# A change to a kernel

A Trainium2 kernel in Tile for eight cores. Each change is traced through the code before it is run; then its result is given, and at the end why.

## The inputs

From the reference program:

~~~python
D_MODEL = 1024
BATCH = 1
SEQ = 4096
DEPTH = 1
CHUNK = 64
Q_BLOCK = 128
FOX_HEADS = 8
FOX_HEAD_DIM = 64
FOX_WIDTH = FOX_HEADS * FOX_HEAD_DIM
RET_HEADS = 4
RET_HEAD_DIM = 128
RET_WIDTH = RET_HEADS * RET_HEAD_DIM
D_MIX = FOX_WIDTH + RET_WIDTH
SPLIT_SIZES = [FOX_WIDTH, FOX_WIDTH, FOX_WIDTH, FOX_WIDTH, FOX_HEADS, RET_WIDTH, RET_WIDTH, RET_WIDTH, RET_WIDTH]
D_IN = sum(SPLIT_SIZES)
ROPE_BASE = 10000.0
NORM_EPS = 1e-6
GN_EPS = 1e-5
kernel_name = "hybrid_fox_retention_block"
_drawn_inputs = setup_float32
def setup_float32(seed: int = 0) -> dict:
    key = jax.random.key(0)
    kx, kg1, kin, kfb, kout, kg2 = jax.random.split(key, 6)
    x = jax.random.normal(kx, (BATCH, SEQ, D_MODEL), jnp.float32)
    pre_norm_gain = 1.0 + 0.02 * jax.random.normal(kg1, (DEPTH, D_MODEL), jnp.float32)
    w_in = jax.random.normal(kin, (DEPTH, D_MODEL, D_IN), jnp.float32) * (D_MODEL ** -0.5)
    fox_forget_bias = jnp.linspace(1.0, 6.0, FOX_HEADS, dtype=jnp.float32)[None, :] + 0.01 * jax.random.normal(kfb, (DEPTH, FOX_HEADS), jnp.float32)
    w_out = jax.random.normal(kout, (DEPTH, D_MIX, D_MODEL), jnp.float32) * (D_MIX ** -0.5)
    post_norm_gain = 1.0 + 0.02 * jax.random.normal(kg2, (DEPTH, D_MODEL), jnp.float32)
    return {"x": x, "pre_norm_gain": pre_norm_gain, "w_in": w_in, "fox_forget_bias": fox_forget_bias, "w_out": w_out, "post_norm_gain": post_norm_gain}
def setup_float32(seed=0):
    import zlib
    import numpy as np
    out = dict(_drawn_inputs(seed))
    spreads = {}
    factors = {}
    for name, (base, spread) in spreads.items():
        noise = np.random.default_rng([zlib.crc32(name.encode()), seed]).standard_normal(out[name].shape)
        drawn = base * np.exp(spread * noise) if base else spread * noise
        out[name] = __import__('jax').numpy.asarray(drawn.astype(out[name].dtype))
    for name, factor in factors.items():
        out[name] = (out[name] * factor).astype(out[name].dtype)
    return out
def setup_inputs():
    return {k: jnp.asarray(v).astype(jnp.bfloat16) for k, v in setup_float32(0).items()}
~~~

## The kernel

This version passes the check below.

~~~python
import numpy as np
import ml_dtypes
import concourse.bass as bass
import concourse.tile as tile
from concourse import mybir
from concourse.libnrt import (
    PhysicalAddress,
    crosses_d2d,
    get_dma_mask_from_physical,
    logical_to_physical_core_id,
)
from concourse.kernels.custom_comms.mesh import (
    tile_mesh_allgather_device,
    tile_mesh_alltoall_device,
)
BF = mybir.dt.bfloat16
F32 = mybir.dt.float32
ACT = mybir.ActivationFunctionType
ALU = mybir.AluOpType
AX = mybir.AxisListType
GROUPS = [list(range(8))]
NP_BF = ml_dtypes.bfloat16
AXES = ("core_a", "core_b", "hbm")
VW = 68
def input_shard_spec():
    return {"x": (None, AXES, None)}
def _tables():
    lg = np.log1p(-np.exp(np.linspace(np.log(1.0 / 32), np.log(1.0 / 512), 4)))
    inv = 1.0 / (10000.0 ** (np.arange(64) / 64.0))
    ang = np.arange(4096)[:, None] * inv[None, :]
    cos, sin = np.cos(ang), np.sin(ang)
    rope = np.stack([cos, -sin, sin], 1).reshape(8, 4, 128, 3, 64).transpose(0, 2, 1, 3, 4)
    rope = np.ascontiguousarray(rope.reshape(8, 128, 768)).astype(NP_BF)
    i = np.arange(128)
    sc = 128.0 ** -0.5
    dec = np.zeros((128, 4, 4, 128))
    for h in range(4):
        for d in range(4):
            m = np.exp(lg[h] * np.abs(128 * d + i[None, :] - i[:, None]))
            if d == 0:
                m = m * ((i[:, None] // 64) <= (i[None, :] // 64))
            dec[:, h, d, :] = m * sc
    dec = dec.reshape(128, 2048).astype(NP_BF)
    loc = np.arange(512)
    qdec = np.exp(lg[:, None] * (loc[None, :] + 1.0))
    qdec = np.broadcast_to(qdec.reshape(1, 2048), (128, 2048)).astype(NP_BF)
    kdec = np.exp(lg[None, None, :] * (511.0 - (np.arange(4)[None, :, None] * 128 + i[:, None, None]))) * sc
    kdec = kdec.reshape(128, 16).astype(np.float32)
    wst = np.zeros((8, 8, 4))
    for r in range(8):
        for s in range(r):
            wst[r, s] = np.exp(lg * 512.0 * (r - 1 - s))
    wst = np.broadcast_to(wst.reshape(8, 1, 32), (8, 128, 32)).astype(np.float32)
    tri = (i[:, None] <= i[None, :]).astype(NP_BF)
    ident = np.eye(128).astype(NP_BF)
    neg = np.where(i[:, None] > i[None, :], -1e30, 0.0).astype(NP_BF)
    ones = np.ones((128, 128)).astype(NP_BF)
    blk = np.zeros((128, 2))
    blk[:64, 0] = 1
    blk[64:, 1] = 1
    cst = np.concatenate([tri, ident, neg, ones, blk.astype(NP_BF)], axis=1)
    return rope, dec, np.ascontiguousarray(qdec), kdec, np.ascontiguousarray(wst), cst
def kernel(tc, ins, outs):
    nc = tc.nc
    out = outs[0]
    rope_np, dec_np, qdec_np, kdec_np, wst_np, cst_np = _tables()
    rope_d = nc.inline_tensor(rope_np, name="ropetab")
    dec_d = nc.inline_tensor(dec_np, name="dectab")
    qdec_d = nc.inline_tensor(qdec_np, name="qdectab")
    kdec_d = nc.inline_tensor(kdec_np, name="kdectab")
    wst_d = nc.inline_tensor(wst_np, name="wsttab")
    cst_d = nc.inline_tensor(cst_np, name="csttab")
    x = ins["x"][0]
    w_in = ins["w_in"][0].rearrange("(k p) c -> p k c", p=128)
    w_out = ins["w_out"][0].rearrange("(k p) c -> p k c", p=128)
    pid = nc.sync.partition_id()
    from contextlib import ExitStack
    with ExitStack() as es:
        cp = es.enter_context(tc.sbuf_pool(name="const", bufs=1))
        wk = es.enter_context(tc.sbuf_pool(name="work", bufs=2))
        pp = es.enter_context(tc.sbuf_pool(name="pt", bufs=3))
        ps_s = es.enter_context(tc.psum_pool(name="ps_s", bufs=2))
        ps_a = es.enter_context(tc.psum_pool(name="ps_a", bufs=1))
        ps_g = es.enter_context(tc.psum_pool(name="ps_g", bufs=2))
        def T(name, shape, dt=BF, tag="", bufs=None):
            return cp.tile(shape, dt, name=name, tag=tag or name, bufs=bufs)
        xin = T("xin", [128, 4, 1024])
        cst = T("cst", [128, 514])
        g1b = T("g1b", [128, 1024])
        nc.scalar.dma_start(out=cst[:, 0:256], in_=cst_d[:, 0:256])
        for t in range(4):
            nc.sync.dma_start(out=xin[:, t, :], in_=x[t * 128:(t + 1) * 128, :])
        nc.scalar.dma_start(out=g1b[:], in_=ins["pre_norm_gain"][0:1, :].broadcast_to([128, 1024]))
        nc.scalar.dma_start(out=cst[:, 256:514], in_=cst_d[:, 256:514])
        tri, ident, neg, ones = cst[:, 0:128], cst[:, 128:256], cst[:, 256:384], cst[:, 384:512]
        def wload(name, c0, n, eng):
            t = T(name, [128, 8, n], tag="w" if n == 512 else "", bufs=4 if n == 512 else None)
            for k in ((0, 4), (4, 8)) if name == "wfv" else ((0, 8),):
                eng.dma_start(out=t[:, k[0]:k[1]], in_=w_in[:, k[0]:k[1], c0:c0 + n])
            return t
        wfv = wload("wfv", 1024, 512, nc.sync)
        wff = wload("wff", 2048, 8, nc.gpsimd)
        fbb = T("fbb", [128, 8])
        nc.gpsimd.dma_start(out=fbb[:], in_=ins["fox_forget_bias"][0:1, :].broadcast_to([128, 8]))
        wfk = wload("wfk", 512, 512, nc.sync)
        wfq = wload("wfq", 0, 512, nc.sync)
        wrk = wload("wrk", 2568, 512, nc.sync)
        rope = T("rope", [128, 4, 3, 64])
        nc.sync.dma_start(out=rope[:], in_=rope_d[bass.ds(pid, 1)].rearrange("o p (t c d) -> p (o t) c d", t=4, c=3))
        kdec = T("kdec", [128, 4, 4], F32)
        nc.sync.dma_start(out=kdec[:], in_=kdec_d[:, :].rearrange("p (t h) -> p t h", t=4))
        wst = T("wst", [128, 8, 4], F32)
        nc.sync.dma_start(out=wst[:], in_=wst_d[bass.ds(pid, 1)].rearrange("o p (r h) -> p (o r) h", r=8))
        wrv = wload("wrv", 3080, 512, nc.sync)
        wrq = wload("wrq", 2056, 512, nc.sync)
        dec = T("dec", [128, 4, 512])
        nc.sync.dma_start(out=dec[:], in_=dec_d[:, :].rearrange("p (h c) -> p h c", h=4))
        qdec = T("qdec", [128, 4, 512])
        nc.sync.dma_start(out=qdec[:], in_=qdec_d[:, :].rearrange("p (h c) -> p h c", h=4))
        wfz = wload("wfz", 1536, 512, nc.sync)
        wrz = wload("wrz", 3592, 512, nc.sync)
        wo = T("wo", [128, 8, 1024])
        nc.sync.dma_start(out=wo[:], in_=w_out)
        g2b = T("g2b", [128, 1024])
        nc.sync.dma_start(out=g2b[:], in_=ins["post_norm_gain"][0:1, :].broadcast_to([128, 1024]))
        mhalf = T("mhalf", [128, 16], F32)
        nc.vector.memset(mhalf[:], -0.5)
        def rsqrt(o, i, n):
            nc.gpsimd.tensor_tensor(out=o, in0=i, in1=mhalf[:, 0:n], op=ALU.pow)
        ENG = mybir.EngineType
        I32 = mybir.dt.int32
        LIMIT = 60.0
        from collections import deque
        from itertools import chain
        es.enter_context(tc.manual_schedule(engines={ENG.PE, ENG.Activation, ENG.DVE, ENG.Pool}))
        xT = T("xT", [128, 8, 512])
        KT = T("KT", [128, 8, 512])
        QT = T("QT", [128, 8, 512])
        nc.gpsimd.memset(QT[64:128].rearrange("p r c -> p (r c)").bitcast(F32), 0.0)
        v_send = T("v_send", [128, 8, 4, VW], tag="vsz")
        one32 = T("one32", [128, 32], F32)
        nc.vector.memset(one32[:], 1.0)
        pf = ps_a.tile([128, 4, 8], F32, name="acc0")
        warm = T("warm", [128, 1], F32)
        nc.scalar.activation(warm[:], one32[:, 0:1], ACT.Square)
        ring = {"wide": True, "n": 0}
        def gtile(shape, dt=F32):
            ring["n"] += 1
            if ring["wide"] and ring["n"] % 2:
                return ps_s.tile(shape, dt, name="st")
            return ps_g.tile(shape, dt, name="g")
        def proj_mm(p, w, t, ks=range(8)):
            for k in ks:
                nc.tensor.matmul(p[:], lhsT=xT[:, k, t * 128:(t + 1) * 128], rhs=w[:, k, :], start=(k == 0), stop=(k == 7))
        def proj_nat(w, t):
            p = gtile([128, 512], F32)
            proj_mm(p, w, t)
            return p
        def norm_stat(t):
            ssq = wk.tile([128, 1], F32, name="ssq", bufs=4)
            if t != 1:
                sq = wk.tile([128, 1024], BF, name="y")
                nc.scalar.activation(sq[:], xin[:, t, :], ACT.Square, accum_out=ssq[:])
            else:
                sqv = wk.tile([128, 1024], BF, name="y")
                nc.vector.scalar_tensor_tensor(out=sqv[:], in0=xin[:, t, :], scalar=1.0, in1=xin[:, t, :], op0=ALU.mult, op1=ALU.mult, accum_out=ssq[:])
            return ssq
        def norm_rstd(ssq):
            ms = wk.tile([128, 1], F32, name="ms", bufs=4)
            nc.vector.tensor_scalar(ms[:], ssq[:], 1.0 / 1024, 1e-6, op0=ALU.mult, op1=ALU.add)
            rstd = wk.tile([128, 1], F32, name="rstd", bufs=4)
            rsqrt(rstd[:], ms[:], 1)
            return rstd
        def norm_scale(t, rstd):
            xs = wk.tile([128, 1024], BF, name="xs")
            nc.vector.scalar_tensor_tensor(out=xs[:], in0=xin[:, t, :], scalar=rstd[:], in1=g1b[:], op0=ALU.mult, op1=ALU.mult)
            return xs
        def norm_tr(t, xs):
            pt = gtile([128, 8, 128], BF)
            for k in range(8):
                nc.tensor.transpose(pt[:, k, :], xs[:, k * 128:(k + 1) * 128], ident)
            nc.scalar.copy(out=xT[:, :, t * 128:(t + 1) * 128], in_=pt[:])
        def v_tile(t):
            for k in range(8):
                nc.tensor.matmul(pf[:, t, :], lhsT=xT[:, k, t * 128:(t + 1) * 128], rhs=wff[:, k, :], start=(k == 0), stop=(k == 7), skip_group_check=True)
            p = proj_nat(wfv, t)
            nc.vector.tensor_copy(out=v_send[:, :, t, 0:64], in_=p[:].rearrange("p (h d) -> p h d", h=8))
        sqs = [norm_stat(t) for t in (0, 1, 2, 3)]
        rstds = [norm_rstd(q) for q in sqs[:2]]
        xs0 = norm_scale(0, rstds[0])
        xs1 = norm_scale(1, rstds[1])
        rstds += [norm_rstd(q) for q in sqs[2:]]
        norm_tr(0, xs0)
        norm_tr(1, xs1)
        xs2 = norm_scale(2, rstds[2])
        v_tile(0)
        norm_tr(2, xs2)
        xs3 = norm_scale(3, rstds[3])
        norm_tr(3, xs3)
        nc.gpsimd.memset(v_send[:, :, :, 64:VW], 2.0)
        nc.gpsimd.memset(KT[64:128].rearrange("p r c -> p (r c)").bitcast(F32), 0.0)
        nc.gpsimd.memset(KT[64:66, :, :], 1.0)
        for t in range(1, 4):
            v_tile(t)
        fl = T("fl", [128, 4, 8], F32)
        nc.vector.tensor_tensor(out=fl[:], in0=pf[:], in1=fbb[:].unsqueeze(1).broadcast_to([128, 4, 8]), op=ALU.add)
        fa = T("fa", [128, 32], F32)
        flf = fl[:].rearrange("p t h -> p (t h)")
        nc.scalar.activation(fa[:], flf, ACT.Abs)
        fe = T("fe", [128, 32], F32)
        nc.scalar.activation(fe[:], fa[:], ACT.Exp, scale=-1.0)
        fln = T("fln", [128, 32], F32)
        nc.scalar.activation(fln[:], fe[:], ACT.Ln, bias=1.0)
        logf = T("logf", [128, 4, 8], F32)
        nc.vector.scalar_tensor_tensor(out=logf[:].rearrange("p t h -> p (t h)"), in0=flf, scalar=0.0, in1=fln[:], op0=ALU.min, op1=ALU.subtract)
        lf_th = logf[:].rearrange("p t h -> p h t")
        nc.vector.tensor_copy(out=v_send[:, :, :, 65], in_=lf_th)
        nc.vector.tensor_tensor(out=v_send[:, :, :, 66], in0=lf_th, in1=v_send[:, :, :, 65], op=ALU.subtract)
        Vr = T("Vr", [128, 32, VW])
        tile_mesh_alltoall_device(tc, Vr[:].rearrange("p (r t) c -> p r (t c)", r=8), v_send[:].rearrange("p r t c -> p r (t c)"), replica_groups=GROUPS)
        for which, w in ((1, wfk), (0, wfq)):
            qk_send = T(f"qk_send{which}", [64, 8, 512], tag="big", bufs=2)
            for m in range(4):
                p = gtile([128, 512], F32)
                for k in range(8):
                    nc.tensor.matmul(p[:], lhsT=w[:, k, m * 128:(m + 1) * 128], rhs=xT[:, k, :], start=(k == 0), stop=(k == 7))
                sc = 1.0 if which else 0.125
                nc.scalar.activation(qk_send[:, 2 * m, :], p[0:64, :], ACT.Copy, scale=sc)
                nc.vector.tensor_scalar(qk_send[:, 2 * m + 1, :], p[64:128, :], sc, None, op0=ALU.mult)
            tile_mesh_alltoall_device(tc, (KT if which else QT)[0:64], qk_send[:], replica_groups=GROUPS)
        qT = T("qT", [128, 4, 512])
        kT = T("kT", [128, 4, 512])
        kd = T("kd", [128, 4, 512], tag="kdz")
        rv = T("rv", [128, 4, 512])
        def rope_mul(which, t, p):
            pb = wk.tile([128, 4, 2, 64], BF, name="pb", tag="th")
            nc.scalar.copy(out=pb[:].rearrange("p h c d -> p (h c d)"), in_=p[:])
            a = wk.tile([128, 4, 2, 64], BF, name="rota")
            bb = wk.tile([128, 4, 2, 64], BF, name="rotb")
            nc.vector.tensor_tensor(out=a[:].rearrange("p h c d -> p (h c) d"), in0=pb[:].rearrange("p h c d -> p (h c) d"), in1=rope[:, t, 0:1, :].broadcast_to([128, 8, 64]), op=ALU.mult)
            for c in range(2):
                nc.vector.tensor_tensor(out=bb[:, :, c, :], in0=pb[:, :, 1 - c, :], in1=rope[:, t, 1 + c:2 + c, :].broadcast_to([128, 4, 64]), op=ALU.mult)
            rot = wk.tile([128, 512], BF, name="rot")
            nc.vector.tensor_tensor(out=rot[:], in0=a[:].rearrange("p h c d -> p (h c d)"), in1=bb[:].rearrange("p h c d -> p (h c d)"), op=ALU.add)
            if which:
                for h in range(4):
                    nc.vector.tensor_scalar(kd[:, t, h * 128:(h + 1) * 128], rot[:, h * 128:(h + 1) * 128], kdec[:, t, h:h + 1], None, op0=ALU.mult)
            return rot
        def ret_tr(which, t, rot, eng):
            pt = gtile([128, 4, 128], BF)
            for h in range(4):
                nc.tensor.transpose(pt[:, h, :], rot[:, h * 128:(h + 1) * 128], ident)
            dst = (kT if which else qT)[:, :, t * 128:(t + 1) * 128]
            if eng == "act":
                nc.scalar.copy(out=dst, in_=pt[:])
            else:
                nc.vector.tensor_copy(out=dst, in_=pt[:])
        pn = ps_a.tile([128, 3, 32], F32, name="acc0")
        hl = T("hl", [128, 2, 32])
        rows = T("rows", [64, 128])
        negc = T("negc", [128, 32], F32)
        cg = T("cg", [128, 32], F32)
        def c_mm():
            pc = gtile([128, 2, 32], F32)
            for a, m in ((0, tri), (1, ones)):
                for c in (65, 66):
                    nc.tensor.matmul(pc[:, a, :], lhsT=m, rhs=Vr[:, :, c], start=(c == 65), stop=(c == 66), skip_group_check=True)
            cc = T("cc", [128, 2, 32], F32)
            nc.vector.tensor_copy(out=cc[:], in_=pc[:])
            incl = T("incl", [128, 32], F32)
            nc.vector.tensor_tensor_scan(out=incl[:], data0=one32[:], data1=cc[:, 1, :], initial=0.0, op0=ALU.mult, op1=ALU.add)
            nc.vector.tensor_tensor(out=cg[:], in0=incl[:], in1=cc[:, 1, :], op=ALU.subtract)
            nc.vector.tensor_tensor(out=cg[:], in0=cg[:], in1=cc[:, 0, :], op=ALU.add)
            nc.vector.tensor_scalar(negc[:], cg[:], -1.0, None, op0=ALU.mult)
        def qk_prod(r):
            prod = wk.tile([64, 2, 512], BF, name="xs")
            nc.vector.tensor_tensor(out=prod[:], in0=QT[0:64, r:r + 2, :], in1=KT[0:64, r:r + 2, :], op=ALU.mult)
            return prod
        def qk_norm_mm(col, r, prod):
            for i in range(8):
                nc.tensor.matmul(pn[:, col, 4 * r + i:4 * r + i + 1], lhsT=prod[:, i // 4, (i % 4) * 128:(i % 4 + 1) * 128], rhs=ones[0:64, 0:1], start=True, stop=True, skip_group_check=True)
        def r_rows():
            rr = T("rr", [128, 32], F32)
            nc.vector.tensor_tensor(out=rr[:], in0=cg[:], in1=pn[:, 0, :], op=ALU.subtract)
            nc.vector.tensor_copy(out=hl[:, 0, :], in_=rr[:])
            nc.vector.tensor_tensor(out=hl[:, 1, :], in0=rr[:], in1=hl[:, 0, :], op=ALU.subtract)
        def r_put(dst):
            pr = gtile([64, 128], BF)
            nc.tensor.transpose(pr[:], hl[:].rearrange("p a j -> p (a j)"), ident)
            nc.vector.tensor_copy(out=rows[:], in_=pr[:])
            for a in range(2):
                nc.sync.dma_start(
                    out=dst[64 + a:65 + a].rearrange("o r (t i) -> o (r t) i", t=4),
                    in_=rows[32 * a:32 * a + 32, :])
        e_all = T("e_all", [128, 8, 512], tag="w", bufs=4)
        def sq_piece(i):
            src = (KT if i < 4 else QT)[0:64, 2 * (i % 4):2 * (i % 4) + 2, :]
            t = wk.tile([64, 2, 512], BF, name="sqp", tag="y")
            nc.scalar.activation(t[:], src, ACT.Square)
            return t
        def sq_mm(i, t):
            qk_norm_mm(2 if i < 4 else 1, 2 * (i % 4), t)
        prev = None
        sqt = {}
        for t in range(4):
            p = proj_nat(wrk, t)
            if t == 3:
                sq_mm(1, sqt.pop(1))
            rot = rope_mul(1, t, p)
            if t > 1:
                sqt[2 * t - 4] = sq_piece(2 * t - 4)
            if prev is not None:
                ret_tr(1, t - 1, prev, "dve")
            prev = rot
            p = proj_nat(wrv, t)
            if t > 1:
                sq_mm(2 * t - 4, sqt.pop(2 * t - 4))
            nc.scalar.copy(out=rv[:, t, :], in_=p[:])
            if t > 1:
                sqt[2 * t - 3] = sq_piece(2 * t - 3)
        pe = ps_a.tile([128, 4, 128], F32, name="acc1")
        def e_mm():
            for h in range(4):
                for t in range(4):
                    nc.tensor.matmul(pe[:, h, :], lhsT=kd[:, t, h * 128:(h + 1) * 128], rhs=rv[:, t, h * 128:(h + 1) * 128], start=(t == 0), stop=(t == 3), skip_group_check=True)
            e_send = T("e_send", [128, 512])
            nc.scalar.copy(out=e_send[:], in_=pe[:].rearrange("p h d -> p (h d)"))
            tile_mesh_allgather_device(tc, e_all[:], e_send[:], "R p f -> S p R f", replica_groups=GROUPS)
        p = proj_nat(wrq, 0)
        sq_mm(3, sqt.pop(3))
        ret_tr(1, 3, prev, "act")
        e_mm()
        rot = rope_mul(0, 0, p)
        sqt[4], sqt[5] = sq_piece(4), sq_piece(5)
        c_mm()
        pr0 = qk_prod(0)
        pr2 = qk_prod(2)
        p = proj_nat(wrq, 1)
        ret_tr(0, 0, rot, "act")
        sq_mm(4, sqt.pop(4))
        sq_mm(5, sqt.pop(5))
        sqt[6], sqt[7] = sq_piece(6), sq_piece(7)
        qk_norm_mm(0, 0, pr0)
        qk_norm_mm(0, 2, pr2)
        pr4 = qk_prod(4)
        pr6 = qk_prod(6)
        rot = rope_mul(0, 1, p)
        p = proj_nat(wrq, 2)
        qk_norm_mm(0, 4, pr4)
        qk_norm_mm(0, 6, pr6)
        sq_mm(6, sqt.pop(6))
        sq_mm(7, sqt.pop(7))
        r_rows()
        nm = T("nm", [128, 2])
        nc.vector.tensor_reduce(out=nm[:], in_=pn[:, 1:3, :], op=ALU.max, axis=AX.X)
        ret_tr(0, 1, rot, "act")
        rot = rope_mul(0, 2, p)
        r_put(QT)
        p = proj_nat(wrq, 3)
        pm = gtile([1, 2, 128], F32)
        for c in range(2):
            nc.tensor.matmul(pm[:, c, :], lhsT=nm[:, c:c + 1], rhs=ident, start=True, stop=True, skip_group_check=True)
        mm = T("mm", [1, 4], F32)
        nc.vector.tensor_reduce(out=mm[:, 0:2], in_=pm[:], op=ALU.max, axis=AX.X)
        nc.vector.tensor_tensor(out=mm[:, 2:3], in0=mm[:, 0:1], in1=mm[:, 1:2], op=ALU.mult)
        unsafe = T("unsafe", [1, 1], I32)
        nc.vector.tensor_scalar(unsafe[:], mm[:, 2:3], (0.5 * LIMIT) ** 2, None, op0=ALU.is_gt)
        ret_tr(0, 2, rot, "act")
        rot3 = rope_mul(0, 3, p)
        def true_max():
            nc.vector.tensor_copy(out=hl[:, 0, :], in_=negc[:])
            nc.vector.tensor_tensor(out=hl[:, 1, :], in0=negc[:], in1=hl[:, 0, :], op=ALU.subtract)
            r_put(KT)
            nc.vector.memset(QT[64:66], 1.0)
            rr = T("rrm", [128, 32], F32)
            qf, kf = QT[:].rearrange("p r c -> p (r c)"), KT[:].rearrange("p r c -> p (r c)")
            with tc.For_i(0, 8) as r:
                m4 = wk.tile([128, 4], F32, name="m4", bufs=1)
                for t in range(4):
                    n = (t + 1) * 128
                    p = gtile([128, 512], F32)
                    nc.tensor.matmul(p[:, 0:n], lhsT=qf[:, bass.ds(r * 512 + t * 128, 128)], rhs=kf[:, bass.ds(r * 512, n)], start=True, stop=False, skip_group_check=True)
                    nc.tensor.matmul(p[:, n - 128:n], lhsT=neg, rhs=ident, start=False, stop=True, skip_group_check=True)
                    nc.vector.tensor_reduce(out=m4[:, t:t + 1], in_=p[:, 0:n], op=ALU.max, axis=AX.X)
                with tc.For_i(0, r) as rk:
                    x4 = wk.tile([128, 4], F32, name="x4", bufs=1)
                    for t in range(4):
                        p = gtile([128, 512], F32)
                        nc.tensor.matmul(p[:], lhsT=qf[:, bass.ds(r * 512 + t * 128, 128)], rhs=kf[:, bass.ds(rk * 512, 512)], start=True, stop=True)
                        nc.vector.tensor_reduce(out=x4[:, t:t + 1], in_=p[:], op=ALU.max, axis=AX.X)
                    nc.vector.tensor_tensor(out=m4[:], in0=m4[:], in1=x4[:], op=ALU.max)
                nc.vector.tensor_copy(out=rr[:, bass.ds(r * 4, 4)], in_=m4[:])
            nc.vector.tensor_scalar(rr[:], rr[:], -1.0, None, op0=ALU.mult)
            nc.vector.tensor_copy(out=hl[:, 0, :], in_=rr[:])
            nc.vector.tensor_tensor(out=hl[:, 1, :], in0=rr[:], in1=hl[:, 0, :], op=ALU.subtract)
            r_put(QT)
            nc.vector.memset(KT[64:66], 1.0)
        o_recvs = [None] * 4
        def units(b):
            us, room = [], [0, 0]
            for j in range(32):
                rj, tj = divmod(j, 4)
                rm = rj if tj <= b else rj + 1
                if rm > 7:
                    continue
                if rm < 4:
                    us.append([(j, rm, 0)])
                    continue
                n = 8 - rm
                bank = next((k for k in range(2) if room[k] >= n), None)
                if bank is None:
                    us.append([])
                    room, bank = [4, 4], 0
                c0 = 4 * bank + 4 - room[bank]
                us[-1].append((j, rm, c0 - rm))
                room[bank] -= n
            return us
        def attention(b):
            acc0 = ps_a.tile([128, 4, 65], F32, name="acc0")
            acc1 = ps_a.tile([128, 4, 65], F32, name="acc1")
            accs = (acc0, acc1)
            pend = []
            def av(unit, P):
                for j, rm, sh in unit:
                    for r in range(rm, 8):
                        c0 = (r + sh) * 128
                        nc.tensor.matmul(accs[r // 4][:, r % 4, :], lhsT=P[:, c0:c0 + 128], rhs=Vr[:, j, 0:65], start=(j == 0 and r % 4 == 0), stop=(j == 4 * r + b), skip_group_check=True)
            def qk(unit):
                st = ps_s.tile([128, 1024], F32, name="st")
                P = pp.tile([128, 1024], BF, name="P")
                for j, rm, sh in unit:
                    rj, tj = divmod(j, 4)
                    lhs = KT[:, rj, tj * 128:(tj + 1) * 128]
                    for hf in range(2):
                        r0, r1 = max(rm, 4 * hf), 4 * hf + 4
                        if r0 >= r1:
                            continue
                        diag = tj == b and r0 <= rj < r1
                        nc.tensor.matmul(st[:, (r0 + sh) * 128:(r1 + sh) * 128], lhsT=lhs, rhs=QT[:, r0:r1, b * 128:(b + 1) * 128], start=True, stop=not diag, skip_group_check=True)
                        if diag:
                            nc.tensor.matmul(st[:, (rj + sh) * 128:(rj + sh + 1) * 128], lhsT=ident, rhs=neg, start=False, stop=True, skip_group_check=True)
                for j, rm, sh in unit:
                    c0, c1 = (rm + sh) * 128, (8 + sh) * 128
                    nc.scalar.activation(P[:, c0:c1], st[:, c0:c1], ACT.Exp, bias=negc[:, j:j + 1])
                return P
            for u in units(b):
                P = qk(u)
                pend.append((u, P))
                if len(pend) > 2:
                    av(*pend.pop(0))
                n = sum(8 - rm for _, rm, _ in u)
                yield n * 102, n * 107 + 60 * len(u)
            for i, a in enumerate(pend):
                yield 600, 1000
                av(*a)
            o_send = wk.tile([128, 8, 64], BF, name="o_send")
            for hf in range(2):
                rec = wk.tile([128, 4], F32, name="rec")
                nc.vector.reciprocal(rec[:], accs[hf][:, :, 64])
                nc.vector.tensor_tensor(out=o_send[:, 4 * hf:4 * hf + 4, :], in0=accs[hf][:, :, 0:64], in1=rec[:].unsqueeze(2).broadcast_to([128, 4, 64]), op=ALU.mult)
            o_recv = T(f"o_recv{b}", [128, 8, 64])
            tile_mesh_alltoall_device(tc, o_recv[:], o_send[:], replica_groups=GROUPS)
            o_recvs[b] = o_recv
        szr = T("szr", [128, 4, 512], tag="kdz")
        szf = T("szf", [128, 4, 512], tag="vsz")
        mixT = T("mixT", [128, 8, 512], tag="w", bufs=4)
        scd = T("scd", [128, 4, 1280], tag="p12")
        soff = (0, 512, 896, 1152)
        qg = T("qg", [128, 4, 512])
        ew = e_all
        def gate(w, g, t):
            p = gtile([128, 512], F32)
            for k in (0, 2, 4):
                proj_mm(p, w, t, range(k, k + 2))
                yield ("mid", 525)
            proj_mm(p, w, t, range(6, 8))
            th = wk.tile([128, 512], BF, name="th", tag="th")
            nc.scalar.activation(th[:], p[:], ACT.Tanh, scale=0.5)
            nc.vector.scalar_tensor_tensor(out=g[:, t, :], in0=th[:], scalar=1.0, in1=p[:], op0=ALU.add, op1=ALU.mult)
            yield 525
        def to_mixT(src, e0, t):
            pt = gtile([128, 4, 128], BF)
            for h in range(4):
                nc.tensor.transpose(pt[:, h, :], src[:, h * 128:(h + 1) * 128], ident)
            nc.vector.tensor_copy(out=mixT[:, e0:e0 + 4, t * 128:(t + 1) * 128], in_=pt[:])
        def ret_out(t, res):
            p = gtile([128, 4, 128], F32)
            for h in range(4):
                for a in range(t + 1):
                    nc.tensor.matmul(p[:, h, :], lhsT=scd[:, h, soff[a] + (t - a) * 128:soff[a] + (t - a + 1) * 128], rhs=rv[:, a, h * 128:(h + 1) * 128], start=(a == 0), stop=False, skip_group_check=True)
                nc.tensor.matmul(p[:, h, :], lhsT=qg[:, h, t * 128:(t + 1) * 128], rhs=ew[:, 0, h * 128:(h + 1) * 128], start=False, stop=True, skip_group_check=True)
                if h < 3:
                    yield ("mid", (t + 2) * 66)
            oret = wk.tile([128, 4, 128], F32, name="oret")
            nc.vector.tensor_copy(out=oret[:], in_=p[:])
            yield (t + 2) * 66
            st6 = wk.tile([128, 4, 6], F32, name="st6")
            mv = wk.tile([128, 4, 2], F32, name="mv")
            for h in range(4):
                nc.vector.bn_stats(st6[:, h, :], oret[:, h, :])
            for h in range(4):
                nc.vector.bn_aggr(mv[:, h, :], st6[:, h, :])
            ve = wk.tile([128, 4], F32, name="ve")
            nc.vector.tensor_scalar(ve[:], mv[:, :, 1], 4.0, 4e-5, op0=ALU.mult, op1=ALU.add)
            rs = wk.tile([128, 4], F32, name="rs")
            rsqrt(rs[:], ve[:], 4)
            yield ("lag", 2500)
            on = wk.tile([128, 512], BF, name="on")
            for h in range(4):
                nc.vector.tensor_scalar(on[:, h * 128:(h + 1) * 128], oret[:, h, :], mv[:, h, 0:1], rs[:, h:h + 1], op0=ALU.subtract, op1=ALU.mult)
            mr = wk.tile([128, 512], BF, name="mr")
            nc.vector.tensor_tensor(out=mr[:], in0=on[:], in1=szr[:, t, :], op=ALU.mult)
            res.append(mr)
            yield 0
        ov = out[0].rearrange("(r t p) d -> t p r d", r=8, t=4)
        def gather_y(t, y, s):
            w = s.stop - s.start
            y_all = T("y_all", [128, 7, w], tag="big", bufs=2)
            with tc.collective(replica_groups=GROUPS, shared_outs=[y_all[:]], sems=2, alternate_barrier_sems=True) as cc:
                for arm in tc.SwitchCoreId([ENG.Pool, ENG.SP], n=128):
                    rank = arm.logical % 8
                    base = arm.logical - rank
                    phys = [logical_to_physical_core_id(base + r, arm.node_id_4) for r in range(8)]
                    adr = [PhysicalAddress.from_phys(p, node_id=arm.node_id_4) for p in phys]
                    mask = [get_dma_mask_from_physical(p, phys[0]) for p in phys]
                    far = [int(crosses_d2d(a.pnc, adr[0].pnc)) for a in adr]
                    if rank == 0:
                        nc.sync.dma_start(out=ov[t][:, 0, s], in_=y[:, s])
                        cc.wait_entry_barrier(synchronizes=[y_all[:]])
                        for grp in range(2):
                            cores = [r for r in range(1, 8) if far[r] == grp]
                            if not cores:
                                continue
                            runs = []
                            for r in cores:
                                if runs and runs[-1][1] == r:
                                    runs[-1][1] = r + 1
                                else:
                                    runs.append([r, r + 1])
                            cc.wait_inc(cc.sems[grp], sum(bin(mask[r]).count("1") for r in cores), acquire=[y_all[:, a - 1:e - 1] for a, e in runs])
                            for a, e in runs:
                                nc.sync.dma_start(out=ov[t][:, a:e, s], in_=y_all[:, a - 1:e - 1])
                    else:
                        cc.remote_dma(y_all[:, rank - 1, :], y[:, s], remote_sem=cc.sems[far[rank]], pid=adr[0].pnc, routing_id=adr[0].rid, dma_engine_mask=mask[rank])
        def out_tile(t):
            last = t == 3
            mf = wk.tile([128, 512], BF, name="mf", bufs=1)
            p0 = [gtile([128, 512], F32) for _ in range(2)] if last else None
            def half(p, n, es):
                for e in es:
                    nc.tensor.matmul(p[:], lhsT=mixT[:, e, t * 128:(t + 1) * 128], rhs=wo[:, e, n * 512:(n + 1) * 512], start=(e == 4), stop=(e == 3))
            if last:
                for n in range(2):
                    half(p0[n], n, (4, 5, 6, 7))
            nc.vector.tensor_tensor(out=mf[:], in0=o_recvs[t][:].rearrange("p h d -> p (h d)"), in1=szf[:, t, :], op=ALU.mult)
            if not last:
                yield ("lag", 2000)
            to_mixT(mf, 0, t)
            yield ("lag", 260 if last else 1500)
            ph = []
            ss2 = wk.tile([128, 2], F32, name="ss2")
            y = wk.tile([128, 1024], BF, name="y")
            for n in range(2):
                if last:
                    p = p0[n]
                else:
                    p = gtile([128, 512], F32)
                    for es in ((4, 5), (6, 7), (0, 1)):
                        half(p, n, es)
                        yield ("mid", 525)
                half(p, n, (0, 1, 2, 3) if last else (2, 3))
                s = slice(n * 512, (n + 1) * 512)
                nc.scalar.activation(y[:, s], p[:], ACT.Square, accum_out=ss2[:, n:n + 1])
                yt = wk.tile([128, 512], F32, name="yt")
                nc.vector.tensor_tensor(out=yt[:], in0=p[:], in1=g2b[:, s], op=ALU.mult)
                ph.append(yt)
                yield 525
            ms = wk.tile([128, 1], F32, name="ms", bufs=4)
            nc.vector.tensor_tensor(out=ms[:], in0=ss2[:, 0:1], in1=ss2[:, 1:2], op=ALU.add)
            nc.vector.tensor_scalar(ms[:], ms[:], 1.0 / 1024, 1e-6, op0=ALU.mult, op1=ALU.add)
            rstd = wk.tile([128, 1], F32, name="rstd", bufs=4)
            rsqrt(rstd[:], ms[:], 1)
            if not last:
                yield ("lag", 2500)
            for n in range(2):
                s = slice(n * 512, (n + 1) * 512)
                nc.vector.scalar_tensor_tensor(out=y[:, s], in0=ph[n][:], scalar=rstd[:], in1=xin[:, t, s], op0=ALU.mult, op1=ALU.add)
                if last:
                    gather_y(t, y, s)
            if not last:
                gather_y(t, y, slice(0, 1024))
        def scores():
            for h in range(4):
                nc.vector.tensor_tensor(out=qg[:, h], in0=qT[:, h], in1=qdec[:, h], op=ALU.mult)
                for a in range(4):
                    n = (4 - a) * 128
                    p = gtile([128, 512], F32)
                    nc.tensor.matmul(p[:, 0:n], lhsT=kT[:, h, a * 128:(a + 1) * 128], rhs=qT[:, h, a * 128:512], start=True, stop=True)
                    nc.vector.tensor_tensor(out=scd[:, h, soff[a]:soff[a] + n], in0=p[:, 0:n], in1=dec[:, h, 0:n], op=ALU.mult)
                    yield n / 1.95
        def state_in():
            for c in range(4):
                r2 = slice(2 * c, 2 * c + 2)
                nc.gpsimd.tensor_tensor(out=ew[:, r2].rearrange("p r (h d) -> p (r h) d", h=4), in0=e_all[:, r2].rearrange("p r (h d) -> p (r h) d", h=4), in1=wst[:, r2].rearrange("p r h -> p (r h)").unsqueeze(2).broadcast_to([128, 8, 128]), op=ALU.mult)
            for n in (4, 2, 1):
                nc.gpsimd.tensor_tensor(out=ew[:, 0:n, :], in0=ew[:, 0:n, :], in1=ew[:, n:2 * n, :], op=ALU.add)
        def weave(main, side):
            for d in main:
                yield d if isinstance(d, tuple) else ("mid", d)
                e = next(side, None)
                if e is not None:
                    yield ("mid", e)
            yield from side
        sched = {"now": 0.0, "budget": 0.0, "mid": None, "mixed": set()}
        main, ready = deque(), []
        def ret_task(t):
            mr = []
            yield from ret_out(t, mr)
            yield ("lag", 3500)
            to_mixT(mr[0], 4, t)
            sched["mixed"].add(t)
            yield 260
        def first_tr():
            ret_tr(0, 3, rot3, "dve")
            yield 260
        main.extend([
            gate(wrz, szr, 0),
            gate(wfz, szf, 0),
            first_tr(),
            weave(chain(gate(wrz, szr, 1), gate(wfz, szf, 1), gate(wrz, szr, 2)), scores()),
            ret_task(0),
            gate(wfz, szf, 2),
            ret_task(1),
            gate(wrz, szr, 3),
            ret_task(2),
            gate(wfz, szf, 3),
            ret_task(3),
        ])
        def pick():
            if sched["mid"]:
                return sched["mid"]
            for i, (at, task) in enumerate(ready):
                if at <= sched["now"]:
                    return ready.pop(i)[1]
            return main.popleft() if main else None
        def pump(drain=False):
            while sched["budget"] > 0 or drain:
                task = pick()
                if task is None:
                    if drain and ready:
                        sched["now"] = min(at for at, _ in ready)
                        continue
                    return
                d = next(task, None)
                sched["mid"] = None
                if d is None:
                    continue
                kind, ns = d if isinstance(d, tuple) else ("go", d)
                if kind == "lag":
                    ready.append((sched["now"] + ns, task))
                    continue
                sched["budget"] -= ns
                sched["now"] += ns
                if kind == "mid":
                    sched["mid"] = task
                else:
                    main.appendleft(task)
        RATIO = 0.55
        state_in()
        sched["budget"] = 4400.0
        pump()
        with tc.If(nc.values_load(unsafe[0:1, 0:1], min_val=0, max_val=1) > 0):
            true_max()
        ring["wide"] = False
        sent = {}
        for b in range(4):
            for pe_ns, act_ns in attention(b):
                fill = max(RATIO * pe_ns, act_ns - pe_ns)
                for t in [t for t, at in sent.items() if sched["now"] - at > 17000 and t in sched["mixed"]]:
                    del sent[t]
                    ready.insert(0, (0.0, out_tile(t)))
                sched["budget"] += fill
                sched["now"] += pe_ns
                pump()
            if b < 3:
                sent[b] = sched["now"]
        ring["wide"] = True
        for t in list(sent):
            ready.append((0.0, out_tile(t)))
        pump(drain=True)
        for _ in out_tile(3):
            pass
~~~

## The check

Each version is built for the chip and then run in the instruction-level simulator with its race detector on. The run must end, and the outputs must be finite and agree with the reference within bounds. A version can fail by a data race, a semaphore race, a deadlock, NaN or inf, wrong values, a read of memory that it has not written, or a refusal by the build. The simulator fills memory that was never written with NaN and refuses most reads of bytes that still belong to an earlier tile. Tile gives a tile its slot at its first write; tiles of one tag take their slots in the order in which the code first writes them, while other ready work may be reordered; a deadlock over slots is found when the kernel is built. The race detector takes semaphore waits and drains, with what follows from them, as order. Queue order serves between TensorE's matmuls and transposes, except in the row-tile case below; on another engine it does not order a compute instruction's write after an earlier compute instruction's read, whatever the distance. It also counts as data races, when nothing orders them, two engines on one PSUM bank and 32-partition quadrant, reads included; two matmuls from different row tiles of one tiling mode into one bank and quadrant; and two Pool instructions in which different Q7 cores both read or both write the same 16 partitions, the cores being counted from each operand's start partition. A wait on an engine's compute instruction covers its earlier compute instructions. Most reads of SBUF or PSUM bytes last written under another tensor's name are refused, padding included.

## Change 1, to the kernel above

~~~diff
--- before.py
+++ after.py
@@ -232,9 +232,11 @@
         kT = T("kT", [128, 4, 512])
         kd = T("kd", [128, 4, 512], tag="kdz")
         rv = T("rv", [128, 4, 512])
-        def rope_mul(which, t, p):
-            pb = wk.tile([128, 4, 2, 64], BF, name="pb", tag="th")
+        def rope_in(p):
+            pb = wk.tile([128, 4, 2, 64], BF, name="pb", tag="on")
             nc.scalar.copy(out=pb[:].rearrange("p h c d -> p (h c d)"), in_=p[:])
+            return pb
+        def rope_mul(which, t, pb):
             a = wk.tile([128, 4, 2, 64], BF, name="rota")
             bb = wk.tile([128, 4, 2, 64], BF, name="rotb")
             nc.vector.tensor_tensor(out=a[:].rearrange("p h c d -> p (h c) d"), in0=pb[:].rearrange("p h c d -> p (h c) d"), in1=rope[:, t, 0:1, :].broadcast_to([128, 8, 64]), op=ALU.mult)
@@ -306,7 +308,7 @@
             p = proj_nat(wrk, t)
             if t == 3:
                 sq_mm(1, sqt.pop(1))
-            rot = rope_mul(1, t, p)
+            rot = rope_mul(1, t, rope_in(p))
             if t > 1:
                 sqt[2 * t - 4] = sq_piece(2 * t - 4)
             if prev is not None:
@@ -330,7 +332,7 @@
         sq_mm(3, sqt.pop(3))
         ret_tr(1, 3, prev, "act")
         e_mm()
-        rot = rope_mul(0, 0, p)
+        rot = rope_mul(0, 0, rope_in(p))
         sqt[4], sqt[5] = sq_piece(4), sq_piece(5)
         c_mm()
         pr0 = qk_prod(0)
@@ -344,7 +346,7 @@
         qk_norm_mm(0, 2, pr2)
         pr4 = qk_prod(4)
         pr6 = qk_prod(6)
-        rot = rope_mul(0, 1, p)
+        rot = rope_mul(0, 1, rope_in(p))
         p = proj_nat(wrq, 2)
         qk_norm_mm(0, 4, pr4)
         qk_norm_mm(0, 6, pr6)
@@ -354,9 +356,9 @@
         nm = T("nm", [128, 2])
         nc.vector.tensor_reduce(out=nm[:], in_=pn[:, 1:3, :], op=ALU.max, axis=AX.X)
         ret_tr(0, 1, rot, "act")
-        rot = rope_mul(0, 2, p)
+        pb2 = rope_in(p)
+        p = proj_nat(wrq, 3)
         r_put(QT)
-        p = proj_nat(wrq, 3)
         pm = gtile([1, 2, 128], F32)
         for c in range(2):
             nc.tensor.matmul(pm[:, c, :], lhsT=nm[:, c:c + 1], rhs=ident, start=True, stop=True, skip_group_check=True)
@@ -365,8 +367,7 @@
         nc.vector.tensor_tensor(out=mm[:, 2:3], in0=mm[:, 0:1], in1=mm[:, 1:2], op=ALU.mult)
         unsafe = T("unsafe", [1, 1], I32)
         nc.vector.tensor_scalar(unsafe[:], mm[:, 2:3], (0.5 * LIMIT) ** 2, None, op0=ALU.is_gt)
-        ret_tr(0, 2, rot, "act")
-        rot3 = rope_mul(0, 3, p)
+        pb3 = rope_in(p)
         def true_max():
             nc.vector.tensor_copy(out=hl[:, 0, :], in_=negc[:])
             nc.vector.tensor_tensor(out=hl[:, 1, :], in0=negc[:], in1=hl[:, 0, :], op=ALU.subtract)
@@ -611,7 +612,7 @@
                 if e is not None:
                     yield ("mid", e)
             yield from side
-        sched = {"now": 0.0, "budget": 0.0, "mid": None, "mixed": set()}
+        sched = {"now": 0.0, "budget": 0.0, "mid": None, "out": False, "mixed": set()}
         main, ready = deque(), []
         def ret_task(t):
             mr = []
@@ -620,13 +621,19 @@
             to_mixT(mr[0], 4, t)
             sched["mixed"].add(t)
             yield 260
-        def first_tr():
-            ret_tr(0, 3, rot3, "dve")
+        def out_task(t):
+            sched["out"] = True
+            yield from out_tile(t)
+            sched["out"] = False
+        def late_tr(t, pb):
+            rot = rope_mul(0, t, pb)
+            yield ("lag", 2500)
+            ret_tr(0, t, rot, "dve")
             yield 260
         main.extend([
-            gate(wrz, szr, 0),
+            late_tr(2, pb2),
+            late_tr(3, pb3),
             gate(wfz, szf, 0),
-            first_tr(),
             weave(chain(gate(wrz, szr, 1), gate(wfz, szf, 1), gate(wrz, szr, 2)), scores()),
             ret_task(0),
             gate(wfz, szf, 2),
@@ -667,8 +674,8 @@
                     main.appendleft(task)
         RATIO = 0.55
         state_in()
-        sched["budget"] = 4400.0
-        pump()
+        for _ in gate(wrz, szr, 0):
+            pass
         with tc.If(nc.values_load(unsafe[0:1, 0:1], min_val=0, max_val=1) > 0):
             true_max()
         ring["wide"] = False
@@ -676,17 +683,19 @@
         for b in range(4):
             for pe_ns, act_ns in attention(b):
                 fill = max(RATIO * pe_ns, act_ns - pe_ns)
-                for t in [t for t, at in sent.items() if sched["now"] - at > 17000 and t in sched["mixed"]]:
+                t = min(sent, default=None)
+                if t is not None and sched["now"] - sent[t] > 17000 and t in sched["mixed"] and not sched["out"]:
                     del sent[t]
-                    ready.insert(0, (0.0, out_tile(t)))
+                    ready.insert(0, (0.0, out_task(t)))
                 sched["budget"] += fill
                 sched["now"] += pe_ns
                 pump()
             if b < 3:
                 sent[b] = sched["now"]
         ring["wide"] = True
+        pump(drain=True)
         for t in list(sent):
-            ready.append((0.0, out_tile(t)))
-        pump(drain=True)
+            ready.append((0.0, out_task(t)))
+            pump(drain=True)
         for _ in out_tile(3):
             pass
~~~

### Trace

1. Hunks in diff order.
 - `rope_mul` is split. `rope_in(p)` makes `pb` under tag "on" (was "th"), written by ScalarE from PSUM; `rope_mul(which, t, pb)` keeps the DVE part.
 - Calls for wrk and for wrq tiles 0 and 1 become `rope_mul(.., rope_in(p))`.
 - wrq tile 2: only `pb2 = rope_in(p)`. `proj_nat(wrq, 3)` moves ahead of `r_put(QT)`. `ret_tr(0, 2, ..)` leaves; `pb3 = rope_in(p)` replaces `rot3`.
 - `sched` gains "out". `out_task` and `late_tr` replace `first_tr`, and `gate(wrz, szr, 0)` leaves `main`.
 - Instead of a 4400 budget and `pump()`, gate(wrz, szr, 0) runs to its end before the If.
 - Out tiles start one at a time by `min(sent)`. The tail drains first, then drains once per remaining tile.

2. Tag "on". `ret_out` has `on = wk.tile([128, 512], BF, name="on")`, 1024 bytes a partition in 2 slots. `pb` is [128,4,2,64] bf16, also 1024 bytes, so space does not change and "th" simply loses a user. First writes in code order: pb for wrk 0..3, pb for wrq 0 and 1, pb2, pb3, then `on` of ret_task(0). pb2 needs the slot of wrq 0's pb, whose DVE readers (`a`, `bb`) are written well before. pb3 needs wrq 1's pb, read by `rope_mul(0, 1, ..)` before r_rows. Could `on` of ret_task(0) be written while pb2 and pb3 still wait for readers that come later in DVE order? That turns on where late_tr runs; step 5 decides it.

3. PSUM ring around the moved projection. Consecutive gtile calls alternate between ps_s and ps_g. Naming the parity of p2 (wrq 2) X: p2 is X, the pt of ret_tr(0,1) is Y, p3 is X, pr of r_put is Y, pm is X, gate(wrz,0)'s p is Y. p3 stays live across pr and pm. pm takes the X slot of p2, which `pb2 = rope_in(p)` has read before pm is written. The gate's p takes the Y slot of ret_tr(0,1), already copied by ScalarE. Two X slots serve p3 and pm together, so no wait points forward.

 Engine orders: PE has proj 3, the pr transpose (needs `hl` from r_rows, earlier on DVE), pm (needs `nm`, earlier on DVE). ScalarE has the ret_tr(0,1) copy, pb2, pb3, tanh. DVE has r_rows, the nm reduce, the rows copy, mm, unsafe, the gate's product. Every dependency goes to an earlier line; no cycle.

4. New names and legality. pb2 and pb3 are written whole by `nc.scalar.copy(out=pb[:]...)`, ScalarE reading PSUM and writing SBUF. `rope_mul` then reads pb and `rope`, both SBUF and both from partition 0. `ret_tr(0, 2, .., "dve")` is a VectorE read of a bf16 PSUM tile; the Trainium skill's PSUM page allows VectorE to read any dtype at an element-aligned address. `rot` has 2 slots: late_tr(2) and late_tr(3) each hold one over the lag, and the earlier rot of wrq 1 was consumed by `ret_tr(0, 1, rot, "act")` before the If. No third rot is made.

5. Does `scores` read qT columns 256:512 before late_tr writes them? `weave` yields only "mid" until its main side ends, so nothing can slip in once it starts; the clock must be run by hand. Start: budget 0, now 0.
 - Unit j=0: n=8, pe 816, fill 448.8, now 816. pump: late_tr(2) emits its rope and goes to ready at 3316; late_tr(3) likewise, 3316. gate(wfz,0) first mid: budget -76.2, now 1341.
 - j=1: n=7, pe 714, fill 392.7: budget 316.5, now 2055; second mid: -208.5, now 2580.
 - j=2: budget 184.2, now 3294; third mid: -340.8, now 3819.
 - j=3: budget 51.9, now 4533; the mid task yields its final 525 as "go": -473.1, now 5058, and gate is put back at the left of main.
 - j=4 (rm=1, n=7): budget -80.4, now 5772; pump does nothing.
 - j=5 (rm=2, n=6): fill 336.6, budget 256.2, now 6384. `pick` has no mid, ready holds at=3316: late_tr(2) does its ret_tr, 260: -3.8.
 - j=6: budget 332.8; late_tr(3) does its ret_tr, budget 72.8. Then the two late_trs and the gate end from main, and only now weave is popped.

 Both qT parts are therefore written before `scores` first reads `qT[:, h]`. This order is fixed when the Python runs. It also answers step 2: the ropes of pb2 and pb3 are emitted in unit 0, long before ret_task(0) writes `on`.

6. The If. pb2 and pb3 live across `tc.If`. true_max touches hl, QT, KT, rrm, m4, x4 and gtiles, none of them tag "on" or "rot". Tile sets the waits for the later DVE reads. gate(wrz, szr, 0) needs xT, wrz and slot "kdz", whose kd was last read by e_mm. Nothing before the If reads szr, and `szr[:, 0]` is there for ret_task(0). szf is first written later than before, still ahead of out_tile.

7. PSUM after the If. `ring["wide"]` is False, so the transposes take "g" (2 slots). gate(wfz,0)'s p has its tanh and product emitted before the pts begin; the pts use one slot each and are copied by DVE at once. During weave one gate p and one scores p are live, which fits 2 slots.

8. Out tasks. Can the flag stick? `out_task` sets it at its first step and clears it after out_tile ends; a lagging task stays in ready and `pump` picks it again. Between insertion and first step a second insertion is conceivable only if sent[1] too is over 17000 old, while sent[0] and sent[1] are about one attention pass (over 20000) apart. out_tile(t) needs szf t and mixed t; the mixed test covers both, since gate(wfz, .., t) precedes ret_task(t) in main.

9. Tail. The first `pump(drain=True)` finishes every gate, ret_task and open out task. Then each remaining t runs alone, then out_tile(3), which needs mixT rows 4..7 of tile 3, put in by ret_task(3). In a pure drain, could three `mr` tiles be live against 2 slots? mr of ret 1 is consumed about 6000 after ret 1's matmuls; wrz 3, ret 2, wfz 3 and ret 3 take about 6500 before ret 3's own 2500 lag. Two at most.

10. Collectives. All cores emit the same order: gathers for t=0,1,2, then two halves for 3, five as before, in rising t. y_all has 2 slots under "big" and y has 2. With out tasks serial, fewer are open at once. The calls and counts inside `tc.collective` are unaltered.

11. Weighing. No step leaves a fault. The riskiest access is the scores read of qT columns 256:512, placed late; it is closed by `if at <= sched["now"]` in pick, with both lags due at 3316 and weave reached only after 6384. What remains uncertain is the collective code and the live tiles across the If. The forecast is a pass.

Verdict before the run: it passes the check (chance of passing: 88 in 100).

### Result

The version passed the check.

## Why change 1 passed

A near version deadlocked:

~~~text
concourse.bass_interp.DeadlockException: Deadlock detected!
Tile yt_2260 (needed by I-2261, InstTensorTensor from kernel.py::576) is waiting for a slot of tag 'yt' (without tag= or offset=, a tile's tag is its name) of pool 'work' (bufs=2); all of that tag's slots are held by yt_2000, yt_2088.
If the tiles on a line above must be live at the same time, raise bufs= for their tag or give some of them another tag.
Core 0, ins I-2274, InstTensorScalarPtr from kernel.py::588 deadlocked waiting for instruction I-2261, InstTensorTensor from kernel.py::576 to start in instruction I-2274
[cut]
~~~

From that version to this one:

~~~diff
--- before.py
+++ after.py
@@ -613,5 +613,5 @@
                     yield ("mid", e)
             yield from side
-        sched = {"now": 0.0, "budget": 0.0, "mid": None, "mixed": set()}
+        sched = {"now": 0.0, "budget": 0.0, "mid": None, "out": False, "mixed": set()}
         main, ready = deque(), []
         def ret_task(t):
@@ -622,4 +622,8 @@
             sched["mixed"].add(t)
             yield 260
+        def out_task(t):
+            sched["out"] = True
+            yield from out_tile(t)
+            sched["out"] = False
         def late_tr(t, pb):
             rot = rope_mul(0, t, pb)
@@ -680,7 +684,8 @@
             for pe_ns, act_ns in attention(b):
                 fill = max(RATIO * pe_ns, act_ns - pe_ns)
-                for t in [t for t, at in sent.items() if sched["now"] - at > 17000 and t in sched["mixed"]]:
+                t = min(sent, default=None)
+                if t is not None and sched["now"] - sent[t] > 17000 and t in sched["mixed"] and not sched["out"]:
                     del sent[t]
-                    ready.insert(0, (0.0, out_tile(t)))
+                    ready.insert(0, (0.0, out_task(t)))
                 sched["budget"] += fill
                 sched["now"] += pe_ns
@@ -689,7 +694,8 @@
                 sent[b] = sched["now"]
         ring["wide"] = True
+        pump(drain=True)
         for t in list(sent):
-            ready.append((0.0, out_tile(t)))
-        pump(drain=True)
+            ready.append((0.0, out_task(t)))
+            pump(drain=True)
         for _ in out_tile(3):
             pass
~~~

The weak place is `yt`. Each `out_tile` writes two of them through `ph.append(yt)`, tag `yt` has 2 slots, and each is held until the final `scalar_tensor_tensor` reads its `ph[n][:]`, which in tiles 0 to 2 comes after `yield ("lag", 2500)`. A second tile's `yt` written in that gap needs a third slot.

The near version had no guard. Its `pick` takes a due task from `ready` before `main.popleft()`, so a second out tile could run between another's halves or during its lag. Its message fits: `yt_2260` waits while `yt_2000` and `yt_2088` hold both slots. `I-2274`, an `InstTensorScalarPtr`, waits for `I-2261`, the write of `yt_2260`, to start; likely `I-2274` is a final read that would free a slot, queued behind that write on VectorE. The message does not show whether the overlap arose in the attention loop or the tail.

The passing version admits one tile by `not sched["out"]`, set and cleared around `yield from out_tile(t)`. The tail drains first, then runs `pump(drain=True)` after each appended task, and `out_tile(3)` follows alone. The deciding rule is Tile's: under `tc.manual_schedule` VectorE keeps the written order, so a write that needs a slot which only a later instruction on VectorE frees deadlocks; the message shows its effect. The original kernel lacks the guard too and passes the check; likely its timing kept the tiles apart (its schedule is not traced here).

On a chip. No chip run of this version is shown, and a pass in the simulator leaves that open.

The trace in hindsight. The forecast was right. Step 6's list of what `true_max` touches omits `rows`, `negc` and `cst` (through `neg` and `ident`), none of which has tag "on" or "rot". Step 5 carried most weight: recounted, both lags fall due at 3316, the budgets run -76.2, -208.5, -340.8, -473.1, -80.4, 256.2, and `weave` comes after both `ret_tr`. Steps 8 and 9 found the serial out tasks, and step 10 applied them to `y` and `y_all`, but none names `yt`, the tag that broke the near version. Step 8's closing argument is thin: a gap between `sent[0]` and `sent[1]` does not exclude a second insertion if `mixed` delays the first. The pass settles that doubt for this schedule only. Step 10 rested on the calls and counts inside `tc.collective` being unaltered, and step 6 on Tile's waits across the If; the pass settles both only for the path that the simulated run took.

To carry over. When a change shifts the timing of interleaved generator tasks, count for each tag the tiles a task holds across its yields, and, where two such tasks together would hold more than the tag has slots, find the line that stops a second such task from writing the same tag before the first one's last read.
